# A change to a kernel

A Trainium2 kernel in Tile. Each change is traced through the code before it is run; then its result is given, and at the end why.

## The inputs

From the reference program:

~~~python
D_MODEL = 1024
BATCH = 1
SEQ = 1024
DEPTH = 1
HEAD_DIM = D_MODEL // 16
CONV_HEADS = 6
POOL_GROUPS = 4
SGU_HEADS = 6
CONV_W = CONV_HEADS * HEAD_DIM
POOL_W = POOL_GROUPS * HEAD_DIM
SGU_W = SGU_HEADS * HEAD_DIM
D_MIX = CONV_W + POOL_W + SGU_W
D_IN = 3 * CONV_W + POOL_W + 2 * SGU_W
CONV_K = 3
POOL_WINDOWS = (2, 4, 8, 16)
CHUNK = 128
N_EXPERTS = 32
N_GROUPS = 4
EXPERTS_PER_GROUP = N_EXPERTS // N_GROUPS
TOP_K = 2
D_FF = D_MODEL // 2
ROW_BLOCK = 128
ADA_CHUNKS = 6
DEEPNORM_ALPHA = (2 * DEPTH) ** 0.25
DEEPNORM_BETA = (8 * DEPTH) ** -0.25
LN_EPS = 1e-5
kernel_name = "hybrid_conv_pool_sgu_grouped_moe_deepnorm"
_drawn_inputs = setup_inputs
def setup_inputs(seed: int = 0) -> dict:
    key = jax.random.key(seed)
    ks = jax.random.split(key, 24)
    f32 = jnp.float32
    nrm = lambda k, shape, sc: jax.random.normal(k, shape, f32) * sc
    L, D = DEPTH, D_MODEL
    return {
        "x": nrm(ks[0], (BATCH, SEQ, D), 1.0),
        "c": nrm(ks[1], (BATCH, D), 1.0),
        "w_ada": nrm(ks[2], (L, D, ADA_CHUNKS * D), 0.5 * D ** -0.5),
        "b_ada": nrm(ks[3], (L, ADA_CHUNKS * D), 0.01),
        "w_in": nrm(ks[4], (L, D, D_IN), D ** -0.5),
        "conv_w": nrm(ks[5], (L, CONV_K, CONV_W), CONV_K ** -0.5),
        "conv_b": nrm(ks[6], (L, CONV_W), 0.01),
        "pool_w": nrm(ks[7], (L, POOL_GROUPS, HEAD_DIM, HEAD_DIM), HEAD_DIM ** -0.5),
        "pool_scale": 1.0 + nrm(ks[8], (L, POOL_W), 0.1),
        "sgu_ln_g": 1.0 + nrm(ks[9], (L, SGU_W), 0.01),
        "sgu_ln_b": nrm(ks[10], (L, SGU_W), 0.01),
        "sgu_w": nrm(ks[11], (L, SGU_HEADS, CHUNK, CHUNK), CHUNK ** -0.5),
        "sgu_b": 1.0 + nrm(ks[12], (L, SGU_HEADS, CHUNK), 0.01),
        "w_out": nrm(ks[13], (L, D_MIX, D), DEEPNORM_BETA * D_MIX ** -0.5),
        "ln1_g": 1.0 + nrm(ks[14], (L, D), 0.01),
        "ln1_b": nrm(ks[15], (L, D), 0.01),
        "w_router": nrm(ks[16], (D, N_EXPERTS), D ** -0.5),
        "b_router": nrm(ks[17], (N_EXPERTS,), 0.01),
        "w_gate": nrm(ks[18], (L, N_EXPERTS, D, D_FF), D ** -0.5),
        "w_up": nrm(ks[19], (L, N_EXPERTS, D, D_FF), D ** -0.5),
        "w_down": nrm(ks[20], (L, N_EXPERTS, D_FF, D), DEEPNORM_BETA * D_FF ** -0.5),
        "ln2_g": 1.0 + nrm(ks[21], (L, D), 0.01),
        "ln2_b": nrm(ks[22], (L, D), 0.01),
    }
def setup_inputs(seed=0):
    import zlib
    import numpy as np
    out = dict(_drawn_inputs(seed))
    spreads = {}
    factors = {'b_ada': 3.76,
     'conv_b': 23.793,
     'pool_scale': 6.601,
     'sgu_ln_g': 23.529,
     'sgu_ln_b': 37.513,
     'sgu_b': 25.058,
     'ln1_g': 4.267,
     'ln1_b': 4.443,
     'b_router': 5.821,
     'ln2_g': 170.983,
     'ln2_b': 172.814}
    for name, (base, spread) in spreads.items():
        noise = np.random.default_rng([zlib.crc32(name.encode()), seed]).standard_normal(out[name].shape)
        drawn = base * np.exp(spread * noise) if base else spread * noise
        out[name] = __import__('jax').numpy.asarray(drawn.astype(out[name].dtype))
    for name, factor in factors.items():
        out[name] = (out[name] * factor).astype(out[name].dtype)
    return out
~~~

## The kernel

This version passes the check below. Parts that the changes do not touch are left out, as marked.

~~~python
from contextlib import ExitStack
import concourse.bass as bass
import concourse.tile as tile
from concourse import mybir
from concourse._compat import with_exitstack
F32 = mybir.dt.float32
F32R = mybir.dt.float32r
BF = mybir.dt.bfloat16
I32 = mybir.dt.int32
U32 = mybir.dt.uint32
AF = mybir.ActivationFunctionType
OP = mybir.AluOpType
AX = mybir.AxisListType
PSUM = bass.MemoryType.PSUM
DRAM = bass.MemoryType.DRAM
P = 128
D = 1024
S = 1024
NT = S // P
KD = D // P
HD = 64
CW = 6 * HD
PW = 4 * HD
SW = 6 * HD
WINS = (2, 4, 8, 16)
NE = 32
NG = 4
EPG = NE // NG
FF = 512
KF = FF // P
ALPHA = 2.0 ** 0.25
EPS = 1e-5
NOTOK = 1 << 16
NOID = 2048
NR = 18
AHEAD, FADE = 8, 12
LAST = 2, 2, 3, 0
@with_exitstack
def hybrid_trunk(ctx: ExitStack, tc: tile.TileContext, x, c, w_ada, b_ada, w_in, conv_w, conv_b,
                 pool_w, pool_scale, sgu_ln_g, sgu_ln_b, sgu_w, sgu_b, w_out, ln1_g, ln1_b,
                 w_router, b_router, w_gate, w_up, w_down, ln2_g, ln2_b, out):
    nc = tc.nc
    x = x[0]
    out = out[0]
    w_ada, b_ada, w_in, conv_w, conv_b = w_ada[0], b_ada[0], w_in[0], conv_w[0], conv_b[0]
    pool_w, pool_scale, sgu_w, sgu_b = pool_w[0], pool_scale[0], sgu_w[0], sgu_b[0]
    w_out, w_gate, w_up, w_down = w_out[0], w_gate[0], w_up[0], w_down[0]
    const = ctx.enter_context(tc.tile_pool(name="const", bufs=1))
    rp = ctx.enter_context(tc.tile_pool(name="rp", bufs=NR))
    qp = ctx.enter_context(tc.tile_pool(name="qp", bufs=12))
    sm = ctx.enter_context(tc.tile_pool(name="sm", bufs=2))
    zps = ctx.enter_context(tc.tile_pool(name="zps", bufs=3, space=PSUM))
    tps = ctx.enter_context(tc.tile_pool(name="tps", bufs=2, space=PSUM))
    dram = ctx.enter_context(tc.tile_pool(name="dram", bufs=1, space=DRAM))
    ctx.enter_context(tc.manual_schedule())
    def rt(shape, name, dt=F32):
        return rp.tile(shape, dt, tag="r", name=name)
    def qt(shape, name, dt=F32):
        return qp.tile(shape, dt, tag="q", name=name)
    def small(shape, name, dt=F32, bufs=2):
        return sm.tile(shape, dt, name=name, tag=name, bufs=bufs)
    def zp(name):
        return zps.tile([P, 2, 512], F32, tag="z", name=name)
    def tp(name):
        return tps.tile([P, 512], F32, tag="t", name=name)
    def flat(ps):
        return ps.rearrange("p a b -> p (a b)")
    def bcast(v, n):
        return bass.AP(tensor=v.tensor, offset=v.offset, ap=[[0, P], [1, n]])
    crow = qt([KD, P], "crow")
    nc.scalar.dma_start(crow, c.rearrange("o (k p) -> (o k) p", p=P))
    rows = qt([30, P], "rows")
    def load_rows():
        for r0, v in ((0, b_ada[0:2 * D].rearrange("(b p) -> b p", p=P)), (16, conv_w.rearrange("j (b p) -> (j b) p", p=P)),
                      (25, conv_b.rearrange("(b p) -> b p", p=P)), (28, pool_scale.rearrange("(b p) -> b p", p=P))):
            nc.scalar.dma_start(rows[r0:r0 + v.shape[0]], v)
    load_rows()
    jp = qt([P, P], "jp", I32)
    nc.gpsimd.iota(jp, pattern=[[1, P]], base=0, channel_multiplier=-1)
    ident = const.tile([P, P], F32, name="ident")
    nc.vector.tensor_scalar(ident, jp, 0.0, None, op0=OP.is_equal)
    upper = const.tile([P, P], BF, name="upper")
    nc.vector.tensor_scalar(upper, jp, 0.0, None, op0=OP.is_ge)
    before = const.tile([P, P], BF, name="before")
    nc.vector.tensor_scalar(before, jp, 0.0, None, op0=OP.is_gt)
    ones = const.tile([P, P], F32, name="ones")
    nc.vector.memset(ones, 1.0)
    ones_b = const.tile([P, P], BF, name="ones_b")
    nc.vector.memset(ones_b, 1.0)
    tid = const.tile([P, NT], I32, name="tid")
    nc.gpsimd.iota(tid, pattern=[[P, NT]], base=0, channel_multiplier=1)
    eid = const.tile([P, NE], F32, name="eid")
    nc.gpsimd.iota(eid, pattern=[[1, NE]], base=0, channel_multiplier=0,
                   allow_small_or_imprecise_dtypes=True)
    gkey = const.tile([P, NG], F32, name="gkey")
    nc.gpsimd.iota(gkey, pattern=[[-1, NG]], base=NG, channel_multiplier=0,
                   allow_small_or_imprecise_dtypes=True)
    rcnt = const.tile([P, 2, 16], F32, name="rcnt")
    cnt = qt([P, 16], "cnt")
    nc.gpsimd.iota(cnt, pattern=[[1, 16]], base=1, channel_multiplier=0,
                   allow_small_or_imprecise_dtypes=True)
    for g, win in enumerate(WINS):
        h0 = HD * (g % 2)
        nc.vector.tensor_scalar(rcnt[h0:h0 + HD, g // 2], cnt[h0:h0 + HD], float(win), None, op0=OP.min)
    nc.vector.reciprocal(rcnt, rcnt)
    warm = const.tile([1, 1], F32, name="warm")
    eps = const.tile([P, 1], F32, name="eps")
    nc.vector.memset(eps, EPS)
    ct_ps = tp("ct_ps")
    nc.tensor.transpose(ct_ps[:, :KD], crow, ident[:KD, :KD])
    cact = const.tile([P, KD], F32, name="cact")
    nc.scalar.activation(cact, ct_ps[:, :KD], AF.Silu)
    par = const.tile([P, 30], F32, name="par")
    def turn_rows():
        ps = tp("pt_ps")
        nc.tensor.transpose(ps[:, :30], rows, ident[:30, :30])
        nc.vector.tensor_copy(par, ps[:, :30])
        nc.vector.tensor_scalar(par[:, KD:2 * KD], par[:, KD:2 * KD], 1.0, None, op0=OP.add)
    pw = const.tile([P, 2, P], F32, name="pw")
    nc.gpsimd.memset(pw, 0.0)
    wr = const.tile([P, KD, NE], F32, name="wr")
    br = const.tile([P, NE], F32, name="br")
    sgu = rt([P, 15, P], "sgu")
    wst, bs, lnv = sgu[:, 0:6], sgu[:, 6:9], sgu[:, 9:15].rearrange("p (i a) b -> p i (a b)", i=2)
    def load_params():
        sw_raw = qt([P, 6, P], "sw_raw")
        nc.sync.dma_start(sw_raw, sgu_w.rearrange("h t s -> t h s"))
        for g in range(4):
            h0 = HD * (g % 2)
            nc.sync.dma_start(pw[h0:h0 + HD, g // 2, h0:h0 + HD], pool_w[g])
        for h in range(2):
            nc.sync.dma_start(bs[h * HD:(h + 1) * HD],
# ... lines 133 to 137 left out
        nc.sync.dma_start(br, bcast(b_router, NE))
        return sw_raw
    def turn_ws(sw_raw, g):
        ps = tp("ws_ps")
        for j in range(3):
            nc.tensor.transpose(ps[:, j * P:(j + 1) * P], sw_raw[:, 3 * g + j], ident)
        nc.vector.tensor_mul(wst[:, 3 * g:3 * g + 3], ps[:, :3 * P].rearrange("p (h t) -> p h t", t=P),
                             upper[:, None, :].to_broadcast([P, 3, P]))
    table = dram.tile([S * NE, 2], I32, name="table")
    hrow = dram.tile([S, D], F32, name="hrow")
    acc_d = dram.tile([S, D], F32, name="acc_d")
    def clear_table():
        fill = qt([P, S * NE // P, 2], "fill", I32)
        nc.gpsimd.memset(fill[:, :, 0], NOTOK)
        nc.gpsimd.memset(fill[:, :, 1], 0)
        nc.gpsimd.dma_start(table.rearrange("(p j) w -> p (j w)", p=P), fill.rearrange("p j w -> p (j w)"))
    QC = D // 4
    cond = const.tile([P, 2, KD], F32, name="cond")
    xq, wq, ada_w = [], [], []
    def load_ada(g):
        for i in range(2):
            w = rt([P, 2, 4, QC], "ada_w")
            for h in range(2):
                c0 = h * D + g * QC
                nc.sync.dma_start(w[:, h], w_ada[4 * i * P:(4 * i + 4) * P, c0:c0 + QC].rearrange(
                    "(k p) c -> p k c", p=P))
            ada_w.append(w)
    def load_xq(g, half):
        if half == 0:
            xq.append(rt([P, 2, 4, QC], "x_q"))
        nc.sync.dma_start(xq[g][:, half], x[half * 512:half * 512 + 512, g * QC:(g + 1) * QC].rearrange(
            "(a p) c -> p a c", p=P))
    def load_wq(g):
        w = qt([P, 2, 3 * P], "w_q")
        nc.sync.dma_start(w, w_in[g * QC:(g + 1) * QC, V0:V0 + SW].rearrange("(k p) n -> p k n", p=P))
        wq.append(w)
    def make_cond(g):
        acc = qt([P, 2, QC], "acc0")
        for k in range(KD):
            w = ada_w[2 * g + k // 4][:, :, k % 4]
            if k == 0:
                nc.vector.tensor_scalar(acc, w, cact[:, 0:1], None, op0=OP.mult)
            else:
                nc.vector.scalar_tensor_tensor(acc, w, cact[:, k:k + 1], acc, op0=OP.mult, op1=OP.add)
            yield
        if g == 0:
            turn_rows()
        ps = tp("cs_ps")
        for h in range(2):
            for j in range(2):
                nc.tensor.transpose(ps[:, (2 * h + j) * P:(2 * h + j + 1) * P], acc[:, h, j * P:(j + 1) * P], ident)
        o = cond[:, :, 2 * g:2 * g + 2]
        nc.vector.tensor_reduce(o, ps.rearrange("p (h j q) -> p h j q", h=2, q=P), axis=AX.X, op=OP.add)
        nc.vector.tensor_add(o, o, par[:, 0:2 * KD].rearrange("p (h k) -> p h k", h=2)[:, :, 2 * g:2 * g + 2])
        yield
# ... lines 193 to 196 left out
    order += [("p", b, P0 + b * P) for b in range(2)] + [("u", b, U0 + b * P) for b in range(3)]
    nb = len(order)
    def load_in(i):
        w = qt([P, KD, P], "w_in")
        c0 = order[i][2]
        nc.sync.dma_start(w, w_in[:, c0:c0 + P].rearrange("(k p) n -> p k n", p=P))
        return w
    def split_in(w):
        wh = qt([P, KD, P], "w_hi", F32R)
        nc.scalar.activation(wh, w, AF.Copy)
        wl = qt([P, KD, P], "w_lo", F32R)
        nc.vector.tensor_sub(wl, w, wh.bitcast(F32))
        return wh, wl
    load_ada(0)
    load_xq(0, 0)
    load_wq(0)
    load_xq(0, 1)
    def load_quarter(g):
        load_ada(g)
        load_wq(g)
        load_xq(g, 0)
        load_xq(g, 1)
# ... lines 219 to 222 left out
    for i in range(4):
        hh.append(rt([P, 2, S], f"hh{i}", F32R))
        hl.append(rt([P, 2, S], f"hl{i}", F32R))
    def make_h(half, k):
        ps = tp("xt_ps")
        for j in range(4):
            nc.tensor.transpose(ps[:, j * P:(j + 1) * P], xq[k // 2][:, half, j, k % 2 * P:(k % 2 + 1) * P], ident)
        hf = qt([P, 512], "hf")
        nc.scalar.activation(hf, ps, AF.Identity, scale=cond[:, 1, k:k + 1], bias=cond[:, 0, k:k + 1])
        o = (slice(None), k % 2, slice(half * 512, half * 512 + 512))
        nc.scalar.activation(hh[k // 2][o], hf, AF.Copy)
        nc.gpsimd.tensor_tensor(hl[k // 2][o], hf, hh[k // 2][o].bitcast(F32), op=OP.subtract)
    def z_part(wh, wl, ps, k, h):
        rhh = hh[k // 2][:, k % 2, h * 512:(h + 1) * 512]
        rhl = hl[k // 2][:, k % 2, h * 512:(h + 1) * 512]
        nc.tensor.matmul(ps[:, h], wh, rhh, start=k == 0, stop=False)
        nc.tensor.matmul(ps[:, h], wh, rhl, start=False, stop=False)
        nc.tensor.matmul(ps[:, h], wl, rhh, start=False, stop=k == KD - 1)
    y = []
    def put_y(b, write):
        if not y:
            y.extend(rt([P, KD, 2 * P], f"y{i}") for i in range(4))
        for i in range(4):
            write(y[i][:, b], slice(2 * i * P, (2 * i + 2) * P))
    gc_sb, gb_sb, pool_in, mixed = {}, {}, {}, {}
    def conv(b, ps):
        pr = qt([P, S], "prod")
        nc.vector.tensor_mul(pr, ps, gc_sb[b])
        acc = qt([P, S], "conv")
        nc.scalar.activation(acc, pr, AF.Identity, scale=par[:, 22 + b:23 + b], bias=par[:, 25 + b:26 + b])
        for lag in (1, 2):
            q = 22 + b - 3 * lag
            nc.vector.scalar_tensor_tensor(acc[:, lag:], pr[:, :S - lag], par[:, q:q + 1], acc[:, lag:],
                                           op0=OP.mult, op1=OP.add)
        put_y(b, lambda o, sl: nc.vector.tensor_mul(o, acc[:, sl], gb_sb[b][:, sl]))
    def pool(b, ps):
        p0 = qt([P, S], "pool0")
        nc.scalar.activation(p0, ps, AF.Copy)
        means = qt([P, S], "poolm")
        cur, width = p0, 1
        while width < WINS[2 * b + 1]:
            nxt = qt([P, S], "poolw")
            nc.vector.tensor_add(nxt[:, width:], cur[:, width:], cur[:, :S - width])
            nc.scalar.activation(nxt[:, :width], cur[:, :width], AF.Copy)
            cur, width = nxt, 2 * width
            for g in (2 * b, 2 * b + 1):
                if WINS[g] == width:
                    sl = slice(HD * (g % 2), HD * (g % 2) + HD)
                    nc.vector.scalar_tensor_tensor(means[sl], cur[sl], 1.0 / width, p0[sl],
                                                   op0=OP.mult, op1=OP.subtract)
                    nc.vector.tensor_mul(means[sl, :width], cur[sl, :width], rcnt[sl, b, :width])
                    nc.vector.tensor_sub(means[sl, :width], means[sl, :width], p0[sl, :width])
        pool_in[b] = means
    def pool_mix(b):
        ps = zp("pm_ps")
        for h in range(2):
            nc.tensor.matmul(ps[:, h], pw[:, b], pool_in[b][:, h * 512:(h + 1) * 512], start=True, stop=True)
        put_y(3 + b, lambda o, sl: nc.scalar.activation(o, flat(ps)[:, sl], AF.Copy, scale=par[:, 28 + b:29 + b]))
    vt, vn = {}, []
    v_mv = const.tile([P, NT, 2], F32, name="v_mv")
    def v_turn(t):
        ps = tp("v_ps")[:, :SW]
        for b in range(3):
            nc.tensor.transpose(ps[:, b * P:(b + 1) * P], vt[b][:, t * P:(t + 1) * P], ident)
        if t % 4 == 0:
            vn.append(rt([P, 4, SW], f"vn{t // 4}"))
        st = small([P, 6], "v_st")
        nc.vector.bn_stats(st, ps)
        nc.vector.bn_aggr(v_mv[:, t], st)
        nc.scalar.activation(vn[t // 4][:, t % 4], ps, AF.Copy)
    def v_norm(g):
        r = v_mv[:, 4 * g:4 * g + 4, 1]
        nc.scalar.activation(r, r, AF.Sqrt, bias=eps)
        nc.vector.reciprocal(r, r)
        for j in range(4):
            o, mv = vn[g][:, j], v_mv[:, 4 * g + j]
            nc.vector.tensor_scalar(o, o, mv[:, 0:1], mv[:, 1:2], op0=OP.subtract, op1=OP.mult)
        for i, op in enumerate((OP.mult, OP.add)):
            nc.gpsimd.tensor_tensor(vn[g], vn[g], lnv[:, i:i + 1].to_broadcast([P, 4, SW]), op=op)
    def sgu_mix(j):
        ps = zp("mix_ps")
        for n in range(NT):
            for h in range(2):
                hd = 2 * j + h
                nc.tensor.matmul(ps[h * HD:(h + 1) * HD, n // 4, (n % 4) * P:(n % 4 + 1) * P],
                                 vn[n // 4][:, n % 4, hd * HD:(hd + 1) * HD], wst[:, hd], start=True, stop=True)
        mixed[j] = qt([P, S], "mix")
        nc.vector.tensor_add(mixed[j].rearrange("p (n t) -> p n t", t=P), flat(ps).rearrange("p (n t) -> p n t", t=P),
                             bs[:, j:j + 1, :].to_broadcast([P, NT, P]))
    g2row = const.tile([P, D], F32, name="g2row")
    later = {}
    def ada_rows(acc, i):
        ps = zp("ada_ps")
        for h in range(2):
            nc.tensor.matmul(ps[:, h], ones, acc[:, i * D + h * 512:i * D + (h + 1) * 512], start=True, stop=True)
        return flat(ps)
    def rest_of_ada():
        w = {}
        def load(i):
            if i < 2 * KD:
                j, k = 1 + i // KD, i % KD
                w[i] = rt([P, 2 * D], "ada_w")
                nc.sync.dma_start(w[i], w_ada[k * P:(k + 1) * P, j * 2 * D:(j + 1) * 2 * D])
        def begin(j):
            later[j] = rt([P, 2 * D], "ada_acc")
            nc.gpsimd.memset(later[j], 0.0)
            nc.gpsimd.dma_start(later[j][0:1], b_ada[None, j * 2 * D:(j + 1) * 2 * D])
        begin(1)
        load(0)
        load(1)
        yield
        for i in range(2 * KD):
            if i == KD:
                yield "rows"
                begin(2)
            a = later[1 + i // KD]
            nc.vector.scalar_tensor_tensor(a, w.pop(i), cact[:, i % KD:i % KD + 1], a, op0=OP.mult, op1=OP.add)
            load(i + 2)
            yield
    def rows_first():
        later["g1"] = qt([P, D], "g1row")
        nc.scalar.activation(later["g1"], ada_rows(later[1], 0), AF.Copy)
        later["sh2"] = qt([P, D], "sh2")
        nc.scalar.activation(later["sh2"], ada_rows(later[1], 1), AF.Copy)
    def load_ln1():
        ln1 = later["ln1"] = rt([P, 2, D], "ln1")
        nc.gpsimd.dma_start(ln1[:, 0], bcast(ln1_g[0], D))
        nc.gpsimd.dma_start(ln1[:, 1], bcast(ln1_b[0], D))
    def rows_second():
        ln1 = later["ln1"]
        mod = later["mod"] = rt([P, 2, D], "mod")
        ps = ada_rows(later[2], 0)
        for h in range(2):
            nc.vector.scalar_tensor_tensor(mod[:, h], ps, 1.0, ln1[:, h], op0=OP.add, op1=OP.mult)
        nc.gpsimd.tensor_tensor(mod[:, 1], mod[:, 1], later["sh2"], op=OP.add)
        nc.scalar.activation(g2row, ada_rows(later[2], 1), AF.Copy)
        nc.scalar.activation(ln1, ln1, AF.Copy, scale=ALPHA)
    def finish(i, ps):
        kind, b, _ = order[i]
        if kind in ("gc", "gb", "v"):
            t = qt([P, S], kind)
            nc.scalar.activation(t, flat(ps), AF.Copy)
            {"gc": gc_sb, "gb": gb_sb, "v": vt}[kind][b] = t
        elif kind == "xc":
            conv(b, flat(ps))
        elif kind == "p":
            pool(b, flat(ps))
        else:
            put_y(5 + b, lambda o, sl: nc.vector.tensor_mul(o, flat(ps)[:, sl], mixed[b][:, sl]))
    ysp = {}
    def split_y(t, k0=0, k1=KD):
        if k0 == 0:
            ysp[t] = qt([P, KD, P], "y_hi", F32R), qt([P, KD, P], "y_lo", F32R)
        hi, lo = (v[:, k0:k1] for v in ysp[t])
        v = y[t // 2][:, k0:k1, t % 2 * P:(t % 2 + 1) * P]
        nc.scalar.activation(hi, v, AF.Copy)
        nc.vector.tensor_sub(lo, v, hi.bitcast(F32))
    woh, wol, wo_raw = [], [], []
    def load_wo(i):
        h, k = divmod(i, 4)
        w = qt([P, 2, 512], "wo_raw")
        nc.sync.dma_start(w, w_out[2 * k * P:(2 * k + 2) * P, h * 512:(h + 1) * 512].rearrange("(k p) n -> p k n", p=P))
        nc.gpsimd.tensor_tensor(w, w, later["g1"][:, None, h * 512:(h + 1) * 512].to_broadcast([P, 2, 512]), op=OP.mult)
        wo_raw.append(w)
    def split_wo(i):
        if i % 2 == 0:
            woh.append(rt([P, 4, 512], "woh", F32R))
            wol.append(rt([P, 4, 512], "wol", F32R))
        sl = slice(i % 2 * 2, i % 2 * 2 + 2)
        nc.scalar.activation(woh[-1][:, sl], wo_raw[i], AF.Copy)
        nc.vector.tensor_sub(wol[-1][:, sl], wo_raw[i], woh[-1][:, sl].bitcast(F32))
    zs3 = [zp("z_ps") for _ in range(3)]
    steps = [(h, k) for g in range(4) for h in range(2) for k in (2 * g, 2 * g + 1)]
    wq_split = {}
    def split_wq(g):
        hi, lo = qt([P, 2, 3 * P], "wq_hi", F32R), qt([P, 2, 3 * P], "wq_lo", F32R)
        nc.scalar.activation(hi, wq[g], AF.Copy)
        nc.vector.tensor_sub(lo, wq[g], hi.bitcast(F32))
        wq_split[g] = hi, lo
    def first_blocks(s):
        h, k = steps[s]
        hi, lo = wq_split[k // 2]
        for i in range(3):
            z_part(hi[:, k % 2, i * P:(i + 1) * P], lo[:, k % 2, i * P:(i + 1) * P], zs3[i], k, h)
    ada_steps = rest_of_ada()
    for _ in make_cond(0):
        pass
    load_quarter(3)
    split_wq(0)
    ahead = make_cond(1)
    for s in range(16):
        g, j = divmod(s, 4)
        make_h(*steps[s])
        for _ in range(2):
            next(ahead, None)
        if s:
            first_blocks(s - 1)
        if j == 2:
            for _ in ahead:
                pass
            if g < 3:
                split_wq(g + 1)
            if g < 2:
                ahead = make_cond(g + 2)
    raw[3] = load_in(3)
    raw[4] = load_in(4)
    first_blocks(15)
    sw_raw = load_params()
    next(ada_steps)
    split[3] = split_in(raw.pop(3))
    for i in range(3):
        finish(i, zs3[i])
    split[4] = split_in(raw.pop(4))
    raw[5] = load_in(5)
    clear_table()
    between = {(3, k): [lambda t=k: v_turn(t)] for k in range(KD)}
    between[4, 1] = [lambda: turn_ws(sw_raw, 0)]
    between[4, 4] = [lambda: turn_ws(sw_raw, 1)]
    for b in range(2):
        between[nb - 3 + b, 3] = [lambda b=b: pool_mix(b)]
    between[nb - 2, 5] = [rows_second]
    for k in range(6):
        between.setdefault((nb - 1, k | 1), []).append(lambda k=k: split_wo(k))
    between[nb - 1, 5].append(lambda: split_y(0, 0, KD - 1))
    rows_due = None
    for i in range(3, nb):
        kind, b, _ = order[i]
        if i + 3 < nb:
            raw[i + 3] = load_in(i + 3)
        if i >= nb - 2:
            for k in range(4):
                load_wo(4 * (i - nb + 2) + k)
        if i == nb - 4:
            load_ln1()
        if kind == "u":
            sgu_mix(b)
        ps = zp("z_ps")
        for k in range(KD):
            for h in range(2):
                z_part(split[i][0][:, k], split[i][1][:, k], ps, k, h)
            for f in between.get((i, k), ()):
                f()
        del split[i]
        finish(i, ps)
        if i + 2 < nb:
            split[i + 2] = split_in(raw.pop(i + 2))
        if i in (3, 4):
            v_norm(i - 3)
        if rows_due == i:
            rows_first()
        for _ in range(2):
            if rows_due is None or i > rows_due:
                if next(ada_steps, None) == "rows":
                    rows_due = i + 1
                    break
    split_y(0, KD - 1, KD)
    for k in range(6, KD):
        split_wo(k)
    xres = {}
    def load_x(i):
        xres[i] = rt([P, 2, D], "x_res")
        nc.sync.dma_start(xres[i], x[2 * i * P:(2 * i + 2) * P].rearrange("(a p) d -> p a d", p=P))
    FIXED, DOUBLE = 4, 6
    perm = const.tile([P, NE], I32, name="perm")
    place_of = {}
    def expert(n):
        if n not in place_of:
            place_of[n] = bass.ds(nc.sync.value_load(perm[0:1, n:n + 1], min_val=0, max_val=NE - 1), 1)
        return place_of[n]
    chunks = []
    for n in range(NE + 1):
        if n < NE:
            chunks += [(w_gate, n, 0), (w_up, n, 0), (w_gate, n, 1), (w_up, n, 1)]
        if n:
            chunks += [(w_down, n - 1, 0), (w_down, n - 1, 1)]
    loaded = []
    over = {}
    def any_chunk(w, h, parts):
        t = parts[0]
        a = w.shape[1] // P // 2
        nc.gpsimd.indirect_dma_start(
            out=t, out_offset=None, in_=w.rearrange("e (p h a) n -> (e p h) (a n)", p=P, h=2, a=a),
            in_offset=bass.IndirectOffsetOnAxis(ap=over["w"][:, h:h + 1], axis=0))
        return split_tile(*parts)
    def load_chunk(queue=nc.sync):
        i = len(loaded)
        if i == len(chunks):
            return
        w, n, h = chunks[i]
        at = w[n:n + 1] if n < FIXED else w[expert(n)]
        t = rt([P, 2048], "w_raw")
        ld = queue.dma_start(t, at.rearrange("o (p a) n -> p (o a n)", p=P)[:, h * 2048:(h + 1) * 2048])
        if flow.gone:
            tc.add_manual_dep(ld.ins, flow.last.ins.name, mybir.DependencyInfo(
                mybir.DependencyClass.Sync, mybir.DependencyReason.DATA), reason="a short queue of loads")
        loaded.append(t)
    def split_tile(w, wh=None, wl=None, later=False):
        if wh is None:
            wh = rt([P, 2048], "wh", F32R)
        nc.scalar.activation(wh, w, AF.Copy)
        if wl is None:
            wl = rt([P, 2048], "wl", F32R)
        def rest():
            nc.vector.tensor_sub(wl, w, wh.bitcast(F32))
        if later:
            return (wh, wl), rest
        rest()
        return wh, wl
    hrows, hts, bases = {}, {}, {}
    def project(t, ps, steps):
        hi, lo = ysp[t]
        for k, h in steps:
            wh, wl = (w[2 * h + k // 4][:, k % 4] for w in (woh, wol))
            nc.tensor.matmul(ps[:, h], hi[:, k], wh, start=k == 0, stop=False)
            nc.tensor.matmul(ps[:, h], hi[:, k], wl, start=False, stop=False)
            nc.tensor.matmul(ps[:, h], lo[:, k], wh, start=False, stop=k == KD - 1)
    def residual(t, ps):
        z = qt([P, D], "z1")
        st = small([P, 2, 6], "n1_st")
        for h in range(2):
            o = slice(h * 512, (h + 1) * 512)
            nc.vector.scalar_tensor_tensor(z[:, o], xres[t // 2][:, t % 2, o], ALPHA, ps[:, h], op0=OP.mult, op1=OP.add)
            nc.vector.bn_stats(st[:, h], z[:, o])
        mv = small([P, 2], "n1_mv")
        nc.vector.bn_aggr(mv, st)
        rs = small([P, 2], "n1_rs")
        nc.scalar.activation(rs[:, 0:1], mv[:, 1:2], AF.Sqrt, bias=eps)
        mod = later["mod"]
        h = qt([P, KD, P], "h2")
        nc.vector.scalar_tensor_tensor(h.rearrange("q k p -> q p k"), z.rearrange("q (p k) -> q p k", k=KD), mv[:, 0:1],
                                       mod[:, 0].rearrange("q (p k) -> q p k", k=KD), op0=OP.subtract, op1=OP.mult)
        nc.vector.reciprocal(rs[:, 0:1], rs[:, 0:1])
        for g in range(2):
            o = h[:, 4 * g:4 * g + 4].rearrange("q k p -> q p k")
            nc.vector.scalar_tensor_tensor(o, o, rs[:, 0:1], mod[:, 1].rearrange("q (p k) -> q p k", k=KD)[
                :, :, 4 * g:4 * g + 4], op0=OP.mult, op1=OP.add)
        hrows[t] = h
        nc.gpsimd.dma_start(hrow[t * P:(t + 1) * P], h.rearrange("q k p -> q (k p)"))
        nc.vector.scalar_tensor_tensor(rs[:, 1:2], mv[:, 0:1], -1.0, rs[:, 0:1], op0=OP.mult, op1=OP.mult)
        bases[t] = z, rs
    def load_table(func):
        nc.scalar.activation(warm, eps[0:1], func)
    def norm_base(t):
        z, rs = bases[t]
        nc.scalar.activation(z, z, AF.Identity, scale=rs[:, 0:1], bias=rs[:, 1:2])
    def store_base(t):
        (xn, _), ln1 = bases.pop(t), later["ln1"]
        nc.gpsimd.tensor_tensor(xn, xn, ln1[:, 0], op=OP.mult)
        nc.gpsimd.tensor_tensor(xn, xn, ln1[:, 1], op=OP.add)
        nc.gpsimd.dma_start(acc_d[t * P:(t + 1) * P], xn)
    seen = const.tile([P, NE], BF, name="seen")
    nc.gpsimd.memset(seen, 0.0)
    spacer = const.tile([1, 1], F32, name="spacer")
    picks, places, logits, scatters = {}, {}, {}, []
    ids = const.tile([P, NE], I32, name="ids")
    tabf = const.tile([P, NE], F32, name="tabf")
    nc.gpsimd.memset(tabf, float(NOID))
    slot = const.tile([P, P], BF, name="slot")
    nc.gpsimd.iota(slot, pattern=[[1, P]], base=0, channel_multiplier=0, allow_small_or_imprecise_dtypes=True)
    tpart = const.tile([P, NT, 2], F32, name="tpart")
    nc.gpsimd.iota(tpart[:, :, 0], pattern=[[0, NT]], base=-P, channel_multiplier=1,
                   allow_small_or_imprecise_dtypes=True)
    nc.gpsimd.iota(tpart[:, :, 1], pattern=[[P, NT]], base=P - NOID, channel_multiplier=0,
                   allow_small_or_imprecise_dtypes=True)
    GROUPS = [(0, 1), (2, 3), (4, 5), (6, 7)]
    GROUP_OF = {t: g for g in GROUPS for t in g}
    def route_turn(t):
        h = hrows.pop(t)
        ht = qt([P, KD, P], "h2t")
        for g in range(2):
            ps = tp("h2t_ps")
            for j in range(4):
                nc.tensor.transpose(ps[:, j * P:(j + 1) * P], h[:, 4 * g + j], ident)
            nc.scalar.activation(ht[:, 4 * g:4 * g + 4], ps.rearrange("p (a b) -> p a b", b=P), AF.Copy)
        hts[t] = ht
    def route_logits(t):
        ht = hts.pop(t)
        ps = tp("lg_ps")[:, :NE]
        for k in range(KD):
            nc.tensor.matmul(ps, ht[:, k], wr[:, k], start=k == 0, stop=k == KD - 1)
        g = GROUP_OF[t]
        if t == g[0]:
            logits[g] = small([P, 2, NE], "lg", bufs=1)
        nc.vector.tensor_add(logits[g][:, t - g[0]], ps, br)
    def route_pick(g):
# ... lines 608 to 610 left out
        def wide(v, k):
            return v.to_broadcast([P, n, k])
        nc.vector.tensor_reduce(m[:, 0], lg, axis=AX.X, op=OP.max)
        nc.vector.tensor_tensor(lg, lg, wide(m[:, 0][:, :, None], NE), op=OP.subtract)
# ... lines 615 to 617 left out
        nc.vector.tensor_copy(pay[:, :n, :, 0], tid[:, g[0]:g[0] + n, None].to_broadcast([P, n, 2]))
        nc.vector.tensor_reduce(m[:, 1], pr, axis=AX.X, op=OP.add)
        nc.vector.reciprocal(m[:, 1], m[:, 1])
        nc.vector.tensor_tensor(pr, pr, wide(m[:, 1][:, :, None], NE), op=OP.mult)
# ... lines 622 to 657 left out
    def route_place(g):
        n = len(g)
        oh, ef, mask, pay, who = picks.pop(g)
        ps = tp("pos_ps")[:, :2 * NE].rearrange("p (n e) -> p n e", e=NE)[:, :n]
        for j in range(n):
            earlier = [mask[:, i] for i in range(j)] + ([seen] if g[0] else [])
            nc.tensor.matmul(ps[:, j], before, mask[:, j], start=True, stop=not earlier)
            for i, e in enumerate(earlier):
                nc.tensor.matmul(ps[:, j], ones_b, e, start=False, stop=i == len(earlier) - 1)
        nc.vector.tensor_tensor(oh, oh, ps[:, :, None, :].to_broadcast([P, n, 2, NE]), op=OP.mult)
        pos = small([P, 2, 2], "r_pos")[:, :n]
        nc.vector.tensor_reduce(pos, oh, axis=AX.X, op=OP.add)
        di = small([P, 2, 2], "r_di", I32)[:, :n]
        nc.vector.scalar_tensor_tensor(di, pos, float(NE), ef, op0=OP.mult, op1=OP.add)
        at = small([P, 4, P], "r_at", BF, bufs=1)
        for i in range(2 * n):
# ... lines 674 to 677 left out
    def route_list(g):
        n = len(g)
        at, who = places[g][2:]
        ps = tp("tab_ps")[:, :NE]
        for i in range(4 * n):
            nc.tensor.matmul(ps, at[:, i // 2], who[:, i // 4, i // 2 % 2, i % 2], start=i == 0, stop=i == 4 * n - 1)
        if g[-1] < NT - 1:
            nc.vector.tensor_add(tabf, tabf, ps)
        else:
            nc.vector.tensor_add(ids, tabf, ps)
    def route_store(g):
        n = len(g)
        di, pay = places.pop(g)[:2]
        for j in range(n):
            for q in range(2):
                nc.gpsimd.memset(spacer, 0.0)
                st = nc.gpsimd.indirect_dma_start(
                    out=table, out_offset=bass.IndirectOffsetOnAxis(ap=di[:, j, q:q + 1], axis=0),
                    in_=pay[:, j, q], in_offset=None)
                for o in scatters:
                    tc.declare_no_dep(st.ins, o.ins, reason="slots of other assignments")
                scatters.append(st)
    class Flow:
        split, gone, others, lead, last = 0, 0, 0, 2, None
    flow, ready = Flow(), []
    def slots_used():
        return len(loaded) + flow.split - 2 * flow.gone + flow.others
    def take(later=False):
        w = split_tile(loaded[flow.split], later=later)
        flow.split += 1
        return w
    def fill(reserve, queue=nc.sync):
        while (len(loaded) < len(chunks) and slots_used() + reserve < NR and
               len(loaded) - flow.gone < max(AHEAD, NR - len(loaded) // FADE)):
            load_chunk(queue)
    def part_gone(last):
        flow.last = last
        flow.gone += 1
        ready.pop(0)
        while flow.split < len(chunks) and flow.split - flow.gone < flow.lead and slots_used() + 1 < NR:
            ready.append(take())
        fill(max(1, 5 - (flow.split - flow.gone)))
    load_x(0)
    load_x(1)
    for t in range(NT):
        ps = zp("o_ps")
        ks = [(k, h) for h in range(2) for k in range(KD)]
        project(t, ps, ks[:2])
# ... lines 726 to 753 left out
        if t == NT - 1:
            flow.others = 3
            first = [take(True)]
            fill(3)
            xg = [qt([P, D], f"xg{i}") for i in range(3)]
# ... lines 759 to 778 left out
    load_table(AF.Silu)
    first.append(take(True))
    route_place(GROUPS[-1])
    route_list(GROUPS[-1])
    left = const.tile([P, 2, NE], F32, name="left")
    trips = const.tile([P, NE], F32, name="trips")
    trip_i = const.tile([P, 1], I32, name="trip_i")
    rowbase = const.tile([P, 3], F32, name="rowbase")
    nc.gpsimd.iota(rowbase[:, 0:2], pattern=[[1, 2]], base=0, channel_multiplier=2,
                   allow_small_or_imprecise_dtypes=True)
    nc.gpsimd.iota(rowbase[:, 2:3], pattern=[[0, 1]], base=0, channel_multiplier=NE,
                   allow_small_or_imprecise_dtypes=True)
    ids2 = const.tile([P, NE], I32, name="ids2")
    wts = const.tile([P, NE], F32, name="wts")
    def count_over():
        ps = tp("cnt_ps")[:, :NE]
        nc.tensor.matmul(ps, ones_b, seen, start=True, stop=True)
        nc.vector.tensor_scalar(left[:, 0], ps, float(-P), None, op0=OP.add)
        nc.vector.memset(left[:, 1], 1.0)
    def most_left(first=False):
# ... lines 799 to 812 left out
        nc.vector.scalar_tensor_tensor(scr, left[:, 1], 1.0, oh, op0=OP.mult, op1=OP.mult, accum_out=ef[:, 1:2])
        nc.vector.scalar_tensor_tensor(left[:, 0], oh, float(-P), left[:, 0], op0=OP.mult, op1=OP.add)
        nc.vector.tensor_add(left[:, 1], left[:, 1], oh)
        at = small([P, 1], "o_at")
        nc.vector.scalar_tensor_tensor(at, ef[:, 1:2], float(P * NE), ef[:, 0:1], op0=OP.mult, op1=OP.add)
        ti = small([P, 1], "o_ti", I32)
        nc.vector.tensor_add(ti, at, rowbase[:, 2:3])
# ... lines 820 to 822 left out
        over["t"] = tb
        return ef, oh
    def swap(ef, oh):
        d = small([P, 2], "o_d")
        nc.vector.tensor_scalar(d[:, 0:1], ef[:, 0:1], -1.0, float(DOUBLE), op0=OP.mult, op1=OP.add)
        nc.vector.scalar_tensor_tensor(perm, oh, d[:, 0:1], eid, op0=OP.mult, op1=OP.add)
        nc.vector.tensor_copy(perm[:, DOUBLE:DOUBLE + 1], ef[:, 0:1])
        scr = small([P, NE], "o_scr", bufs=1)
        idf = small([P, NE], "o_idf", bufs=1)
        nc.vector.tensor_copy(idf, ids)
        nc.vector.scalar_tensor_tensor(scr, idf, 1.0, oh, op0=OP.mult, op1=OP.mult, accum_out=d[:, 0:1])
        nc.vector.tensor_sub(d[:, 1:2], idf[:, DOUBLE:DOUBLE + 1], d[:, 0:1])
        nc.vector.scalar_tensor_tensor(ids2, oh, d[:, 1:2], idf, op0=OP.mult, op1=OP.add)
        nc.vector.tensor_copy(ids2[:, DOUBLE:DOUBLE + 1], d[:, 0:1])
    def swap_weights(oh):
        d = small([P, 1], "o_dw")
        scr = small([P, NE], "o_scr", bufs=1)
        raw = tab.bitcast(F32)[:, :, 1]
        nc.vector.scalar_tensor_tensor(scr, raw, 1.0, oh, op0=OP.mult, op1=OP.mult, accum_out=d)
        nc.vector.tensor_scalar(wts, oh, -1.0, 1.0, op0=OP.mult, op1=OP.add)
        nc.vector.tensor_mul(wts, wts, raw)
        nc.vector.scalar_tensor_tensor(wts, oh, raw[:, DOUBLE:DOUBLE + 1], wts, op0=OP.mult, op1=OP.add)
        nc.vector.tensor_copy(wts[:, DOUBLE:DOUBLE + 1], d)
    def count_trips():
        nc.vector.tensor_scalar(trips, left[:, 0], 0.0, None, op0=OP.is_gt)
        for m in range(1, S // P - 1):
            nc.vector.scalar_tensor_tensor(trips, left[:, 0], float(m * P), trips, op0=OP.is_gt, op1=OP.add)
        tot = small([P, 1], "o_tot")
        nc.vector.tensor_reduce(tot, trips, axis=AX.X, op=OP.add)
        nc.vector.tensor_copy(trip_i, tot)
    def weight_rows(ef):
        at = small([P, 1], "o_at")
        nc.vector.tensor_scalar(at, ef[:, 0:1], float(2 * P), None, op0=OP.mult)
        wi = small([P, 2], "o_wi", I32)
        nc.vector.tensor_scalar(wi, rowbase[:, 0:2], at, None, op0=OP.add)
        over["w"] = wi
    bound = S - 1
    seq = [(n, i) for n in range(NE) for i in range(2 if n == DOUBLE else 1)]
    def slots(b):
        n, i = b
        return over["t"][:, 0:1] if i else (ids if n < FIXED else ids2)[:, n:n + 1]
    def weights(b):
        n, i = b
        return over["t"].bitcast(F32)[:, 1:2] if i else wts[:, n:n + 1]
    def gather(idx, dst):
        nc.gpsimd.indirect_dma_start(
            out=dst, out_offset=None, in_=hrow, in_offset=bass.IndirectOffsetOnAxis(ap=idx, axis=0),
            bounds_check=bound, oob_is_err=False)
    xs, hs = {}, {}
    def turn_part(e, src, g):
        if g == 0:
            xs[e] = qt([P, KD, P], "x_hi", F32R), qt([P, KD, P], "x_lo", F32R)
        hi, lo = xs[e]
        ps = tp("xg_ps")
        for j in range(4):
            nc.tensor.transpose(ps[:, j * P:(j + 1) * P], src[:, (4 * g + j) * P:(4 * g + j + 1) * P], ident)
        o = hi[:, 4 * g:4 * g + 4].rearrange("p a b -> p (a b)")
        nc.scalar.activation(o, ps, AF.Copy)
        nc.vector.tensor_sub(lo[:, 4 * g:4 * g + 4].rearrange("p a b -> p (a b)"), ps, o.bitcast(F32))
    def gate_up_part(e, ps, k, m, part):
        hi, lo = xs[e]
        wh, wl = part
        for k in range(k, k + 4):
            o = slice((k % 4) * 512, (k % 4 + 1) * 512)
            nc.tensor.matmul(ps[:, m], hi[:, k], wh[:, o], start=k == 0, stop=False)
            nc.tensor.matmul(ps[:, m], hi[:, k], wl[:, o], start=False, stop=False)
            last = nc.tensor.matmul(ps[:, m], lo[:, k], wh[:, o], start=False, stop=k == KD - 1)
        return last
    GU_ORDER = ((0, 0), (0, 1), (4, 0), (4, 1))
    def swiglu(e, ps):
        gh = qt([P, 2, FF], "m_gh")
        g, h = gh[:, 0], gh[:, 1].rearrange("q (k p) -> q k p", k=KF)
        nc.scalar.activation(g, ps[:, 0], AF.Silu)
        nc.vector.tensor_mul(h.rearrange("q k p -> q p k"), g.rearrange("q (p k) -> q p k", k=KF),
                             ps[:, 1].rearrange("q (p k) -> q p k", k=KF))
        hs[e] = h
    def turn_h(e):
        h = hs.pop(e)
        ps = tp("mh_ps")
        for j in range(KF):
            nc.tensor.transpose(ps[:, j * P:(j + 1) * P], h[:, j], ident)
        hl_ = qt([P, 2, KF, P], "m_hl", F32R)
        hi, lo = hl_[:, 0], hl_[:, 1]
        nc.scalar.activation(hi.rearrange("p a b -> p (a b)"), ps, AF.Copy)
        nc.vector.tensor_sub(lo.rearrange("p a b -> p (a b)"), ps, hi.rearrange("p a b -> p (a b)").bitcast(F32))
        return hi, lo
    def down_part(hl_, ps, i, part):
        hi, lo = hl_
        wh, wl = part
        for k in (2 * i, 2 * i + 1):
            for h in range(2):
                o = slice((k % 2) * D + h * 512, (k % 2) * D + h * 512 + 512)
                nc.tensor.matmul(ps[:, h], hi[:, k], wh[:, o], start=k == 0, stop=False)
                nc.tensor.matmul(ps[:, h], hi[:, k], wl[:, o], start=False, stop=False)
                last = nc.tensor.matmul(ps[:, h], lo[:, k], wh[:, o], start=False, stop=k == KF - 1)
        return last
    def give(ps, wgt, idx):
        o = qt([P, D], "m_o")
        nc.vector.scalar_tensor_tensor(o, flat(ps), wgt, g2row, op0=OP.mult, op1=OP.mult)
        nc.gpsimd.indirect_dma_start(
            out=acc_d, out_offset=bass.IndirectOffsetOnAxis(ap=idx, axis=0), in_=o, in_offset=None,
            bounds_check=bound, oob_is_err=False, compute_op=OP.add)
    sent = [0]
    ln2 = []
    def load_ln2():
        ln2.append(rt([P, 2, D], "ln2"))
        nc.sync.dma_start(ln2[0][:, 0], bcast(ln2_g[0], D))
        nc.sync.dma_start(ln2[0][:, 1], bcast(ln2_b[0], D))
    def gather_to(q):
        while sent[0] < min(q, len(seq)):
            gather(slots(seq[sent[0]]), xg[sent[0] % 3])
            sent[0] += 1
    def turn_blocks(n, g):
        for b in seq:
            if b[0] == n:
                turn_part(b, xg[seq.index(b) % 3], g)
# ... lines 939 to 946 left out
    tab = const.tile([P, NE, 2], I32, name="tab")
    nc.gpsimd.dma_start(tab, table[0:P * NE].rearrange("(p e) w -> p e w", p=P))
    count_over()
    chosen = most_left(True)
    swap(*chosen)
    done = []
    for n in range(NE):
# ... lines 954 to 956 left out
        ps = [zp("gu_ps") for _ in now]
        def gate_up(i):
            for b, p in zip(now, ps):
                last = gate_up_part(b, p, *GU_ORDER[i], ready[0])
            if i == 3:
                for b, p in zip(now, ps):
                    swiglu(b, p)
            part_gone(last)
        def down(blocks, turned, between=None):
            po = [zp("d_ps") for _ in blocks]
            for i in range(2):
                for p, v in zip(po, turned):
                    last = down_part(v, p, i, ready[0])
                if i == 0 and between:
                    between()
                part_gone(last)
            for b, p in zip(blocks, po):
                give(p, weights(b), slots(b))
# ... lines 975 to 1006 left out
        ps = zp("gu_ps")
# ... lines 1008 to 1021 left out
    mv2 = const.tile([P, NT, 2], F32, name="mv2")
    def first_stats(t):
        z, mv = zt[t // 2][:, t % 2], mv2[:, t]
        st = small([P, 2, 6], "n2_st")
        for h in range(2):
            nc.vector.bn_stats(st[:, h], z[:, h * 512:(h + 1) * 512])
        nc.vector.bn_aggr(mv, st)
        nc.vector.tensor_scalar(mv[:, 0:1], mv[:, 0:1], -1.0, None, op0=OP.mult)
        nc.scalar.activation(mv[:, 1:2], mv[:, 1:2], AF.Sqrt, bias=eps)
    def mean(t):
        scr = qt([P, D], "scr")
        nc.scalar.activation(scr, zt[t // 2][:, t % 2], AF.Copy, scale=-1.0 / D, accum_out=mv2[:, t, 0:1])
    def deviation(t):
        mv = mv2[:, t]
        scr = qt([P, D], "scr")
        nc.scalar.activation(scr, zt[t // 2][:, t % 2], AF.Square, bias=mv[:, 0:1], accum_out=mv[:, 1:2])
        nc.scalar.activation(mv[:, 1:2], mv[:, 1:2], AF.Sqrt, bias=eps, scale=1.0 / D)
    def affine(t):
        z, mv = zt[t // 2][:, t % 2], mv2[:, t]
        nc.vector.reciprocal(mv[:, 1:2], mv[:, 1:2])
        nc.vector.scalar_tensor_tensor(z, z, mv[:, 0:1], ln2[:, 0], op0=OP.add, op1=OP.mult)
        w = D // 2 if t == NT - 1 else D
        for o in range(0, D, w):
            sl = slice(o, o + w)
            nc.vector.scalar_tensor_tensor(z[:, sl], z[:, sl], mv[:, 1:2], ln2[:, 1, sl], op0=OP.mult, op1=OP.add)
            nc.sync.dma_start(out[t * P:(t + 1) * P, sl], z[:, sl])
# ... lines 1048 to 1055 left out
_INS = ["x", "c", "w_ada", "b_ada", "w_in", "conv_w", "conv_b", "pool_w", "pool_scale", "sgu_ln_g", "sgu_ln_b",
        "sgu_w", "sgu_b", "w_out", "ln1_g", "ln1_b", "w_router", "b_router", "w_gate", "w_up", "w_down",
        "ln2_g", "ln2_b"]
def kernel(**inputs):
# ... lines 1060 to 1064 left out
    for name in _INS:
        a = _np.ascontiguousarray(inputs[name])
        arrays[f"in_{name}_dram"] = a
        args[name] = nc.dram_tensor(f"in_{name}_dram", a.shape, mybir.dt.from_np(a.dtype), kind="ExternalInput").ap()
    out = nc.dram_tensor("out_0_dram", (1, S, D), F32, kind="ExternalOutput").ap()
# ... lines 1070 to 1074 left out
~~~

## The check

Each version is built for the chip and then run in the instruction-level simulator with its race detector on. The run must end, and the outputs must be finite and agree with the reference within bounds. A version can fail by a data race, a semaphore race, a deadlock, NaN or inf, wrong values, a read of memory that it has not written, or a refusal by the build. The simulator fills memory that was never written with NaN and refuses most reads of bytes that still belong to an earlier tile. Tile gives a tile its slot at its first write; tiles of one tag take their slots in the order in which the code first writes them, while other ready work may be reordered; a deadlock over slots is found when the kernel is built.

## Change 1, to the kernel above

~~~diff
--- before.py
+++ after.py
@@ -83,8 +83,8 @@
     nc.vector.tensor_scalar(upper, jp, 0.0, None, op0=OP.is_ge)
     before = const.tile([P, P], BF, name="before")
     nc.vector.tensor_scalar(before, jp, 0.0, None, op0=OP.is_gt)
-    ones = const.tile([P, P], F32, name="ones")
-    nc.vector.memset(ones, 1.0)
+    ones = const.tile([P, P], F32R, name="ones")
+    nc.vector.tensor_scalar(ones, jp, 0.0, 1.0, op0=OP.mult, op1=OP.add)
     ones_b = const.tile([P, P], BF, name="ones_b")
     nc.vector.memset(ones_b, 1.0)
     tid = const.tile([P, NT], I32, name="tid")
@@ -311,11 +311,22 @@
                              bs[:, j:j + 1, :].to_broadcast([P, NT, P]))
     g2row = const.tile([P, D], F32, name="g2row")
     later = {}
-    def ada_rows(acc, i):
-        ps = zp("ada_ps")
-        for h in range(2):
-            nc.tensor.matmul(ps[:, h], ones, acc[:, i * D + h * 512:i * D + (h + 1) * 512], start=True, stop=True)
-        return flat(ps)
+    def ada_rows(j, i, use):
+        parts, ps = [], []
+        def split_half(h):
+            parts.append(qt([P, 2, 512], "ada_hl", F32R))
+            hi, lo = (parts[h][:, q] for q in range(2))
+            a = later[j][:, i * D + h * 512:i * D + (h + 1) * 512]
+            nc.scalar.activation(hi, a, AF.Copy)
+            nc.vector.tensor_sub(lo, a, hi.bitcast(F32))
+        def sums(h):
+            if h == 0:
+                ps.append(zp("ada_ps"))
+            for q in range(2):
+                nc.tensor.matmul(ps[0][:, h], ones, parts[h][:, q], start=q == 0, stop=q == 1)
+            if h == 1:
+                use(flat(ps[0]))
+        return [lambda h=h, f=f: f(h) for h in range(2) for f in (split_half, sums)]
     def rest_of_ada():
         w = {}
         def load(i):
@@ -339,24 +350,24 @@
             nc.vector.scalar_tensor_tensor(a, w.pop(i), cact[:, i % KD:i % KD + 1], a, op0=OP.mult, op1=OP.add)
             load(i + 2)
             yield
-    def rows_first():
-        later["g1"] = qt([P, D], "g1row")
-        nc.scalar.activation(later["g1"], ada_rows(later[1], 0), AF.Copy)
-        later["sh2"] = qt([P, D], "sh2")
-        nc.scalar.activation(later["sh2"], ada_rows(later[1], 1), AF.Copy)
+    def row(name):
+        def use(ps):
+            later[name] = qt([P, D], name)
+            nc.scalar.activation(later[name], ps, AF.Copy)
+        return use
     def load_ln1():
         ln1 = later["ln1"] = rt([P, 2, D], "ln1")
         nc.gpsimd.dma_start(ln1[:, 0], bcast(ln1_g[0], D))
         nc.gpsimd.dma_start(ln1[:, 1], bcast(ln1_b[0], D))
-    def rows_second():
+    def modulation(ps):
         ln1 = later["ln1"]
         mod = later["mod"] = rt([P, 2, D], "mod")
-        ps = ada_rows(later[2], 0)
         for h in range(2):
             nc.vector.scalar_tensor_tensor(mod[:, h], ps, 1.0, ln1[:, h], op0=OP.add, op1=OP.mult)
         nc.gpsimd.tensor_tensor(mod[:, 1], mod[:, 1], later["sh2"], op=OP.add)
-        nc.scalar.activation(g2row, ada_rows(later[2], 1), AF.Copy)
         nc.scalar.activation(ln1, ln1, AF.Copy, scale=ALPHA)
+    def gate2(ps):
+        nc.scalar.activation(g2row, ps, AF.Copy)
     def finish(i, ps):
         kind, b, _ = order[i]
         if kind in ("gc", "gb", "v"):
@@ -440,7 +451,8 @@
     between[4, 4] = [lambda: turn_ws(sw_raw, 1)]
     for b in range(2):
         between[nb - 3 + b, 3] = [lambda b=b: pool_mix(b)]
-    between[nb - 2, 5] = [rows_second]
+    for k, f in enumerate(ada_rows(2, 0, modulation) + ada_rows(2, 1, gate2)):
+        between.setdefault((nb - 2, k), []).append(f)
     for k in range(6):
         between.setdefault((nb - 1, k | 1), []).append(lambda k=k: split_wo(k))
     between[nb - 1, 5].append(lambda: split_y(0, 0, KD - 1))
@@ -469,12 +481,15 @@
         if i in (3, 4):
             v_norm(i - 3)
         if rows_due == i:
-            rows_first()
+            for k, f in enumerate(ada_rows(1, 0, row("g1")) + ada_rows(1, 1, row("sh2"))):
+                between.setdefault((i + 1, k), []).append(f)
         for _ in range(2):
             if rows_due is None or i > rows_due:
-                if next(ada_steps, None) == "rows":
+                s = next(ada_steps, "end")
+                if s == "rows":
                     rows_due = i + 1
                     break
+                if s == "end": print("END", i, nb)
     split_y(0, KD - 1, KD)
     for k in range(6, KD):
         split_wo(k)
~~~

### Trace

1. Hunks in order.
 - `ones` becomes F32R and is written by `tensor_scalar` from `jp` instead of a memset.
 - `ada_rows(j, i, use)` now returns four closures. They use tag "q" tiles `ada_hl` ([P,2,512] F32R, 4096 bytes) and one tag "z" tile `ada_ps`.
 - `rows_first` becomes `row(name)`, writing q tiles `g1` and `sh2`. `rows_second` becomes `modulation` (rp tile `mod`) and `gate2` (`g2row`).
 - `between[nb - 2, 5]` is replaced by eight closures at (nb-2, 0..7).
 - `rows_first()` is replaced by eight closures at (i+1, 0..7).
 - The `next(ada_steps)` result gains an "end" value and a print.

2. `ones`. `jp` is I32, holds j-p, and is already read by VectorE for `ident`. The new line gives jp*0+1 = 1 everywhere, finite. The output is SBUF F32R, a dtype that VectorE already writes in `w_lo`. The only printed reader is `sums`, whose moving operand is F32R too. Both matmul operands match, and `hi` plus `lo` carries the F32 value as in `split_in`. No fault here.

3. Schedule of the generator. D_IN is 3*384+256+2*384 = 2176 = 17*128, so nb = 17; the last five entries are p at 12, 13 and u at 14, 15, 16. The call before the loop does `begin(1)` and two loads. Trips i=3,4,5,6 do steps 0..7. Trip i=7 gets "rows", so rows_due = 8 and the inner loop breaks. At i=8 the closures go into (9, 0..7), before trip 9 reads `between.get`. At i=8 the test `i > rows_due` is false, so nothing else steps. Trips 9..12 do steps 8..15. Trip 13 ends the generator and prints. `later[2]` is complete at the end of trip 12 and read from trip 15. The print changes no instruction.

4. Late binding. Is `later[2]` looked up while absent, since `ada_rows(2, ...)` is called before the loop? `a = later[j][...]` sits inside `split_half`, so it runs at trip 15, after `begin(2)` at trip 9. `parts` and `ps` are per-call lists, filled in the order split 0, sums 0, split 1, sums 1. `h=h, f=f` binds each closure. Names are in order.

5. Readers of the rows. `later["g1"]` is written at (9,3) and read by `load_wo` at trip 15. `later["sh2"]` is written at (9,7) and read in `modulation` at (15,3). `ln1` is loaded at trip 13; outside `modulation`, `mod` is first read after the loop. Every name has its writer ahead of it.

6. PSUM. `ps[0][:, h]` is one 2 KiB bank; each h has its own `start=q == 0` and `stop=q == 1`, so no group clears another's bits (the Trainium skill's PSUM page: `first_mm` clears one whole bank in the written quadrants). At (15,3) the z tiles in use are `z_ps`, `ada_ps` and `pm_ps`: three of three. `mix_ps` was evacuated into `mixed[1]`. The second `ada_ps` comes at (15,5), after `modulation` and the `put_y` of the pool mix. This fits.

7. Tag "r" at trip 9: hh/hl 8, y 4, vn 2, sgu 1, `later[1]` 1, two `ada_w` = 18 of 18. `begin(2)` comes at the end of trip 9, when `later[1]` has had its last read at (9,6). At (15,3): 8+4+2+1, plus ln1, `later[2]` and mod = 18. This holds as well.

8. Tag "q" at trip 9. Live: raw[11] and raw[12] = 2; split[9] and split[10] = 4. The exact order of conv kinds is in left-out lines; if they go block by block, at most gc and gb add 2. `ada_hl` peaks at 2 and g1 adds 1: at most 11. In the second group one row, two `ada_hl` and finally sh2 stay within 12, since parts are released after their sums. No block is seen in this trip.

9. Tag "q" at trip 15, before the first new closure:
 - split[15] hi and lo: 2, read by `z_part` up to k=7.
 - split[16] hi and lo: 2, because trip 14 runs `split[i + 2] = split_in(raw.pop(i + 2))`. They are read in trip 16.
 - `load_wo(0..3)`: 4 `wo_raw`, whose readers `split_wo` run in trip 16 or later.
 - g1: 1, also needed by `load_wo(4..7)` in trip 16.
 - sh2: 1, read in `modulation` at (15,3).
 - `mixed[1]`: 1, read in `finish(15)`.
 - `pool_in[1]`: 1, written by `finish(13)` and read by `pool_mix(1)` at (15,3).
 The sum is 2+2+4+1+1+1+1 = 12, exactly `bufs=12`. The old `rows_second` took no q tile, so 12 sufficed.

10. The 13th tile. At (15,0), `parts.append(qt([P, 2, 512], "ada_hl", F32R))` is first written by `nc.scalar.activation(hi, a, AF.Copy)` and needs a slot. Which of the twelve can be freed first?
 - `wo_raw`, g1 and split[16] wait for trip 16.
 - sh2 waits for `modulation`, which needs both sums and so both `ada_hl` tiles: circular.
 - `pool_in[1]` waits for `pool_mix(1)` on TensorE, written after `sums(0)` at (15,1). Its `pm_ps` also follows `ada_ps` in tag "z", and `ada_ps` is first written by `sums(0)`, which reads the missing tile: circular.
 - `mixed[1]` waits for `finish(15)`, which needs `z_part` of k=2..7.
 - split[15] waits for `z_part` k=7, also after `sums(0)` in code order.

11. Could TensorE run `z_part` k=2..7 ahead of `sums(0)`? Those matmuls do not depend on `ada_hl`, so a scheduler free to reorder would free split[15] and escape. The kernel enters `tc.manual_schedule()`, and its interleaving through `between` makes sense only where issue follows the code. In that order `sums(0)` stands before `z_part` k=2, and the Trainium skill states that matmuls start and complete in program order. The cycle is then: slot for `ada_hl`, `sums(0)`, later TensorE work, release of a q slot.

12. Could one of the twelve be counted wrongly? `mixed[0]` was last read in `finish(14)` and `pool_in[0]` at (14,3); both are already excluded. All raw tiles are consumed by trip 14's split. In trip 16 the same counting gives split[16] 2 + wo_raw 8 + g1 1 + mixed[2] 1 = 12, agreeing with the pool size. The count stands.

13. Weighing. Types, names, PSUM groups, the r tag and the values all close. The one failure found is slot exhaustion of tag "q" at (15,0): twelve live tiles, each release behind work that waits for the thirteenth or behind it on TensorE. It is met at build, before any value is computed. The forecast is a deadlock over slots; the remaining doubt is whether the builder may move the later `z_part` matmuls forward.

Verdict before the run: it deadlocks (chance of passing: 13 in 100).

### Result

The version deadlocked.

~~~text
DeadlockException: Deadlock detected!
Tile ada_hl_1575 (needed by I-1576, InstActivation from kernel.py::320) is waiting for a slot of tag 'q' of pool 'qp' (bufs=12); all of that tag's slots are held by g1_1115, mix_1566, poolm_1431, sh2_1152, w_hi_1450, w_hi_1533, w_lo_1452, w_lo_1535, wo_raw_1537, wo_raw_1540, wo_raw_1543, wo_raw_1546.
If the tiles on a line above must be live at the same time, raise bufs= for their tag or give some of them another tag.
  line 1085, in kernel: with tile.TileContext(nc) as tc:
~~~

## Trying a fix

Steps 9 and 10 found it: the message's `ada_hl_1575` is the thirteenth "q" tile against bufs=12, and its twelve holders match step 9's list, four `wo_raw` included. One trip earlier, `later[2]` and `ln1` are ready and no `wo_raw` exists.

~~~diff
--- before.py
+++ after.py
@@ -453,5 +453,5 @@
         between[nb - 3 + b, 3] = [lambda b=b: pool_mix(b)]
     for k, f in enumerate(ada_rows(2, 0, modulation) + ada_rows(2, 1, gate2)):
-        between.setdefault((nb - 2, k), []).append(f)
+        between.setdefault((nb - 3, k), []).append(f)
     for k in range(6):
         between.setdefault((nb - 1, k | 1), []).append(lambda k=k: split_wo(k))
~~~

At trip 14 tag "q" holds two splits (4), raw[16], g1, sh2, mixed[0] and both pool_in: 10, plus two `ada_hl` makes 12. Tag "r" reaches 18 with `mod`. Tag "z" rotates as before around `pool_mix(0)`. Trip 15 then holds 11 "q" tiles. Both counts are exact fits, and values behind the deadlock remain unproved, so some risk stays. Chance of passing: 88 in 100.

The patched version passed the check.

The run confirms that the moved closures build, finish without a race and agree with the reference; the patched version was not run on a chip. The patch cures the fault and keeps the change whole. It gives up the free "q" slots of trip 14 and places `mod` one trip earlier. Loading part of `wo_raw` after `modulation` in trip 15 is another place to mend, untested.

## Why change 1 failed

A tile's first write needs a free slot of its tag, and a deadlock arises when every holder's release stands behind that write. The check's description gives the slot at the first write, and the message names the tile that waits for one. Before the change the old `rows_second` took no q tile, so the full pool at trip 15 did no harm.

On a chip. The build stops while the instructions are being ordered, so no program exists and nothing reaches a chip.

The trace in hindsight. The forecast was right. Steps 9 and 10 decided it, and both hold. Step 8 partly rested on the left-out order of the conv kinds. Step 11 rested on a guess about `tc.manual_schedule()`: matmul order on TensorE does not by itself say whether the builder may move `z_part` k=2..7 ahead of `sums(0)`. The message settles that doubt for this build: split[15] and `poolm` were still held. The pass of the patched version supports the closing on `ones`, which it leaves unchanged, and those on the names and tag "r", although it writes `mod` one trip earlier, at the same count of 18.

To carry over. When a change adds tiles of a shared tag, list that tag's live tiles at the place of each new first write, prefetched loads included. Where they fill `bufs`, check whether any of them can be released by work that does not wait for the new tile, whether through its data, through a slot or through the kept order of an engine.
